# A change to a kernel

A Trainium2 kernel in raw Bass. Each change is traced through the code before it is run; then its result is given, and at the end why.

## The inputs

From the reference program:

~~~python
D_MODEL = 1024
BATCH = 1
SEQ = 256
DEPTH = 1
DEC_BATCH = 8
DEC_SEQ = 16
PAST_LEN = 256
CHUNK = 64
D_MIX = D_MODEL
GDN_HEADS = 4
GDN_HEAD_DIM = 128
GDN_WIDTH = GDN_HEADS * GDN_HEAD_DIM
QKV_CONV_WIDTH = 4
CONF_WIDTH = D_MIX - GDN_WIDTH
DW_CONV_WIDTH = 31
N_EXPERTS = 32
TOP_K = 4
D_EXPERT = 1024
SWIGLU_LIMIT = 7.0
SWIGLU_ALPHA = 1.702
MOE_BLOCK = 128
RMS_EPS = 1e-6
LN_EPS = 1e-5
L2_EPS = 1e-6
QKV_COLS = 3 * GDN_WIDTH
Z_COLS = GDN_WIDTH
BETA_COLS = GDN_HEADS
DECAY_COLS = GDN_HEADS
GLU_COLS = 2 * CONF_WIDTH
D_IN_PROJ = QKV_COLS + Z_COLS + BETA_COLS + DECAY_COLS + GLU_COLS
SPLITS = (QKV_COLS, QKV_COLS + Z_COLS, QKV_COLS + Z_COLS + BETA_COLS,
          QKV_COLS + Z_COLS + BETA_COLS + DECAY_COLS)
kernel_name = "hymba_gdn_conformer_moe_stream_step"
_drawn_inputs = setup_inputs
def setup_inputs(seed: int = 0) -> dict:
    key = jax.random.key(seed)
    ks = jax.random.split(key, 32)
    f32 = jnp.float32
    nrm = lambda k, shape, s: jax.random.normal(k, shape, f32) * s
    dt = jnp.exp(jax.random.uniform(ks[10], (DEPTH, GDN_HEADS), f32, np.log(1e-3), np.log(1e-1)))
    return {
        "x_prompt": nrm(ks[0], (BATCH, SEQ, D_MODEL), 1.0),
        "x_sample": nrm(ks[1], (DEC_BATCH, DEC_SEQ, D_MODEL), 1.0),
        "state_gdn": nrm(ks[2], (DEPTH, DEC_BATCH, GDN_HEADS, GDN_HEAD_DIM, GDN_HEAD_DIM), 0.1),
        "state_qkv_conv": nrm(ks[3], (DEPTH, DEC_BATCH, QKV_CONV_WIDTH - 1, QKV_COLS), 1.0),
        "state_dwconv": nrm(ks[4], (DEPTH, DEC_BATCH, DW_CONV_WIDTH - 1, CONF_WIDTH), 0.5),
        "norm_mix_g": 1.0 + nrm(ks[5], (DEPTH, D_MODEL), 0.02),
        "w_in": nrm(ks[6], (DEPTH, D_MODEL, D_IN_PROJ), D_MODEL ** -0.5),
        "w_conv_qkv": nrm(ks[7], (DEPTH, QKV_CONV_WIDTH, QKV_COLS), QKV_CONV_WIDTH ** -0.5),
        "a_log": jnp.log(jax.random.uniform(ks[8], (DEPTH, GDN_HEADS), f32, 1.0, 16.0)),
        "dt_bias": dt + jnp.log(-jnp.expm1(-dt)),
        "w_onorm": 1.0 + nrm(ks[9], (DEPTH, GDN_HEAD_DIM), 0.02),
        "b_glu": nrm(ks[11], (DEPTH, GLU_COLS), 0.02),
        "w_dw": nrm(ks[12], (DEPTH, DW_CONV_WIDTH, CONF_WIDTH), DW_CONV_WIDTH ** -0.5),
        "b_dw": nrm(ks[13], (DEPTH, CONF_WIDTH), 0.02),
        "ln_g": 1.0 + nrm(ks[14], (DEPTH, CONF_WIDTH), 0.02),
        "ln_b": nrm(ks[15], (DEPTH, CONF_WIDTH), 0.02),
        "w_out": nrm(ks[16], (DEPTH, D_MIX, D_MODEL), D_MIX ** -0.5),
        "norm_ffn_g": 1.0 + nrm(ks[17], (DEPTH, D_MODEL), 0.02),
        "w_router": nrm(ks[18], (DEPTH, D_MODEL, N_EXPERTS), D_MODEL ** -0.5),
        "b_router": nrm(ks[19], (DEPTH, N_EXPERTS), 0.01),
        "w_gate_up": nrm(ks[20], (DEPTH, N_EXPERTS, D_MODEL, 2 * D_EXPERT), D_MODEL ** -0.5),
        "b_gate_up": nrm(ks[21], (DEPTH, N_EXPERTS, 2 * D_EXPERT), 0.01),
        "w_down": nrm(ks[22], (DEPTH, N_EXPERTS, D_EXPERT, D_MODEL), D_EXPERT ** -0.5),
        "b_down": nrm(ks[23], (DEPTH, N_EXPERTS, D_MODEL), 0.01),
        "norm_final_g": 1.0 + nrm(ks[24], (D_MODEL,), 0.02),
    }
def setup_inputs(seed=0):
    import zlib
    import numpy as np
    out = dict(_drawn_inputs(seed))
    spreads = {}
    factors = {'b_gate_up': 8.0, 'b_down': 8.0, 'norm_final_g': 2.842}
    for name, (base, spread) in spreads.items():
        noise = np.random.default_rng([zlib.crc32(name.encode()), seed]).standard_normal(out[name].shape)
        drawn = base * np.exp(spread * noise) if base else spread * noise
        out[name] = __import__('jax').numpy.asarray(drawn.astype(out[name].dtype))
    for name, factor in factors.items():
        out[name] = (out[name] * factor).astype(out[name].dtype)
    return out
~~~

## The kernel

This version passes the check below. Parts that the changes do not touch are left out, as marked.

~~~python
from contextlib import ExitStack
import numpy as np
import concourse.bass as bass
from concourse import mybir
F32 = mybir.dt.float32
BF16 = mybir.dt.bfloat16
I32 = mybir.dt.int32
U32 = mybir.dt.uint32
ALU = mybir.AluOpType
ACT = mybir.ActivationFunctionType
AX_X = mybir.AxisListType.X
P = 128
D = 1024
KD = D // P
NT = 3
T = NT * P
TP = 256
NB, TS = 8, 16
H = 4
QW, DW = 4, 31
QC, CC = 12, 4
# ... lines 22 to 24 left out
NE, TOPK = 32, 4
F = 1024
BLK = 64
NX = (T * TOPK) // (BLK + 1)
NSLOT = 12
SLOT = 2 * F
RMS_EPS, LN_EPS, L2_EPS = 1e-6, 1e-5, 1e-6
LIMIT, ALPHA = 7.0, 1.702
NPAIR = NE // 2
# ... lines 34 to 41 left out
X_IOTA, X_BLK, X_SEL = 0, 64, 64 + NB
NXC = 64 + NB + NE + 1
# ... lines 44 to 49 left out
class Count:
    def __init__(self, sem):
        self.sem, self.n = sem, 0
    def inc(self, ins):
        self.n += 1
        ins.then_inc(self.sem, 1)
        return self.n
# ... lines 57 to 64 stand in the diff
        def sem(name):
            return ctx.enter_context(nc.semaphore(name))
        ring = sb("ring", [P, NSLOT * SLOT])
        mats = sb("mats", [P, (len(MATS) + 1) * P])
        cst = sb("cst", [P, NXC])
        par = sb("par", [P, NPARAM])
        win = sb("win", [P, 2 * KD * 512])
        hT = sb("hT", [P, KD * T])
        xt = sb("xt", [P, NT * D])
        qkvc = sb("qkvc", [P, QC * T])
        zs = sb("zs", [P, CC * T])
        cb = sb("cb", [P, CC * T])
# ... lines 77 to 80 left out
        gates_t = sb("gates_t", [P, 12 * 17])
        epst = sb("epst", [P, 12])
        bank = [ctx.enter_context(nc.psum_tensor(f"bank{i}", [P, 512], F32))[:, :] for i in range(8)]
        def mat(name):
            return mats[:, M[name] * P:(M[name] + 1) * P]
# ... lines 86 to 96 left out
        eg_ = scratch(T * H)
# ... lines 98 to 128 left out
        hq = cb[:, CC * NB * 30:CC * NB * 30 + QC * NB * 3].rearrange("p (c b j) -> p c b j", c=QC, b=NB)
        xt3 = xt[:].rearrange("p (n d) -> p n d", n=NT)
        gcol = [gates_t[:, 12 * i:12 * i + 12] for i in range(15)]
        (y_, ab_, e1_, l1_, bl_, beta, g_, gc, ec, bec, ed, ea, bk, rq, rk) = gcol
# ... lines 133 to 151 stand in the diff
        sm = [0]
        def srow(n):
            sm[0] += n
            assert sm[0] <= CC * T
            return small[:, sm[0] - n:sm[0]]
        wr = ust[:, 0:KD * NE].rearrange("p (k e) -> p k e", k=KD)
        lg = srow(NT * NE).rearrange("p (n e) -> p n e", n=NT)
# ... lines 159 to 193 stand in the diff
        s_ba_in, s_xt, s_gff, s_wr = sem("ba_in"), sem("x_in"), sem("gffn_in"), sem("router_in")
# ... lines 195 to 198 left out
        s_proj, s_evac = sem("proj_ready"), sem("proj_taken")
# ... lines 200 to 212 left out
        s_qg, s_t1, s_t1e = sem("q_decayed"), sem("stream_terms"), sem("stream_terms_taken")
# ... lines 214 to 242 stand in the diff
        s_ones, s_up, s_tap0, s_prd, s_padd = (sem(x) for x in (
# ... lines 244 to 246 left out
        JOBS = [("ga", 0), ("ga", 1), ("gb", 0), ("gb", 1), ("ga", 2), ("ga", 3), ("gb", 2), ("gb", 3)] + \
# ... lines 248 to 254 left out
        TILES = range(NT)
# ... lines 256 to 262 left out
                LT_AT[l_, n_] = k_
        N_STEPS = k_
        OUT_BANK = ((0, 4), (5, 6), (0, 4))
        LOGIT_BANK = (5, 6, 0)
        STATE_BANK = (1, 3, 4)
        def halves(x, l, which):
            return x.rearrange("p (g two s) -> p g two s", two=2, s=1 << l)[:, :, which]
        smp4 = s_smp.rearrange("p (b h v) -> p b h v", b=NB, h=H)
        k_only = [flat(vb_, 0), flat(vb_, 1), flat(vb_, 2), flat(kd_, 0), flat(kd_, 1), flat(kbe_, 0), flat(kbe_, 1),
                  flat(kd_, 2)]
        added = [qkvc[:, NT * D + 512 * i:NT * D + 512 * (i + 1)] for i in range(3)]
        def put_u(engine, c, done):
            engine.tensor_tensor(ux3[:, c, DW - 1:US], zs3[:, c, 0:TP], oT3[:, c, 0:TP], ALU.mult).then_inc(done, 1)
            engine.tensor_tensor(ux3[:, c, US:].rearrange("p (b e) -> p b e", b=NB)[:, :, DW - 1:],
                                 zs3[:, c, TP:].rearrange("p (b t) -> p b t", b=NB),
                                 oT3[:, c, TP:].rearrange("p (b t) -> p b t", b=NB), ALU.mult).then_inc(done, 1)
        block = ctx.enter_context(nc.Block())
        @block.sync
        def _(sp):
            sp.dma_start(hT3, xT.rearrange("(k p) t -> p k t", p=P)).then_inc(s_xT, 16)
            def load_win(i):
                c = CHUNKS[i]
                if i >= 2:
                    sp.wait_ge(s_proj, 4 * (i - 1))
# ... lines 287 to 299 left out
            for j in range(3):
                rows = braw[NE * j:NE * (j + 1), :]
# ... lines 302 to 317 left out
            def load_expert(ld, e, value):
                for i, r in enumerate(range(NSLOT) if value else FIRST_ORDER):
# ... lines 320 to 322 left out
                    if not value and s == 0:
                        ld.wait_ge(s_s, NB + 2)
# ... lines 325 to 339 left out
            sp.wait_ge(s_tabs, 1)
            n_extra = sp.value_load(tab[0:1, NX:NX + 1], min_val=0, max_val=NX)
            with sp.Fori(0, NX) as i:
                with sp.If(i < n_extra):
# ... lines 344 to 350 stand in the diff
        def _(pool):
            order = Count(s_pool)
            def link(ins):
                pool.wait_ge(s_pool, order.inc(ins))
            pool.memset(mat("ones"), 1.0).then_inc(s_ones, 1)
# ... lines 356 to 361 left out
            for c in range(CC):
                pool.tensor_copy(ux3[:, c, US:].rearrange("p (b e) -> p b e", b=NB)[:, :, 0:DW - 1],
                                 hu[:, c]).then_inc(s_ext, 1)
# ... lines 365 to 376 stand in the diff
                put_u(pool, c, s_up)
            for k in range(N_PROD):
# ... lines 379 to 384 left out
                pool.tensor_tensor(cb3[:, c], cb3[:, c], prod[k % 3], ALU.add).then_inc(s_padd, 1)
            pool.wait_ge(s_tail, 4)
            for i in range(2):
                pool.wait_ge(s_padd, N_PROD - 1 + i)
                pool.tensor_tensor(cb3[:, 2 + i], cb3[:, 2 + i], tail[:, i], ALU.add).then_inc(s_padd, 1)
# ... lines 390 to 427 left out
            for b in range(NB):
                pool.tensor_tensor(smp4[:, b], smp4[:, b],
                                   tile4(eg_, 2)[:, :, TS * b + TS - 1:TS * b + TS].to_broadcast([P, H, P]),
                                   ALU.mult).then_inc(s_dec, 1)
            pool.wait_ge(s_v, NT)
# ... lines 433 to 477 stand in the diff
            act.dma_start(mats[:, P:len(MATS) * P], consts[:, P:len(MATS) * P]).then_inc(s_cst, 16)
            act.dma_start(cst[:], consts[:, len(MATS) * P:]).then_inc(s_cst, 16)
            act.dma_start(cb[:, 0:CC * NB * 30], hist_u).then_inc(s_hist, 16)
            act.dma_start(cb[:, CC * NB * 30:CC * NB * 30 + QC * NB * 3], hist_q).then_inc(s_hist, 16)
            act.dma_start(s_smp.rearrange("p (b v) -> p b v", v=P),
                          state_gdn.rearrange("b h k v -> k (b h) v")).then_inc(s_state, 16)
            for n in TILES:
                src = x_prompt[n * P:(n + 1) * P, :] if n < 2 else x_sample
                act.dma_start(xt3[:, n, :], src).then_inc(s_xt, 16)
# ... lines 487 to 491 left out
            act.activation(rB, bank[4][:, 0:T], ACT.Sqrt, bias=epst[:, 0:1], scale=1.0 / D).then_inc(s_rt, 1)
            act.wait_ge(s_par, 16)
            def evac(j):
                kind, c = JOBS[j]
# ... lines 496 to 536 left out
            for j in range(JQ, JQ + QC):
# ... lines 538 to 550 left out
                if j == JZ - 2:
                    act.wait_ge(s_cn, 1)
                    act.activation(nrm24, bank[5][:, 96:96 + 2 * NT * H], ACT.Sqrt, bias=epst[:, 2:3]).then_inc(s_nroot, 1)
            assert made[0] >= N_PROD
            act.wait_ge(s_cs, 1)
            act.activation(ec, bank[5][:, 32:44], ACT.Exp).then_inc(s_cse, 1)
            act.activation(ed, bank[5][:, 64:76], ACT.Exp).then_inc(s_cse, 1)
            act.activation(gc, bank[5][:, 32:44], ACT.Copy).then_inc(s_cse, 1)
# ... lines 559 to 562 left out
            def copy_heads(dst, src, cols, n):
# ... lines 564 to 570 stand in the diff
                act.activation(flat(eg_, n), bank[bk0], ACT.Exp).then_inc(s_gBc, 1)
                act.wait_ge(s_dif, H * (n + 1))
                act.activation(flat(x_, n), flat(x_, n), ACT.Exp).then_inc(s_dT, 1)
# ... lines 574 to 578 left out
            for n in TILES:
                act.wait_ge(s_tr, n + 1)
                act.activation(flat(d_, n), bank[2 * n], ACT.Copy).then_inc(s_d1, 1)
            for l, ns in levels():
                for n in ns:
                    act.wait_ge(s_x, LT_AT[l, n])
                    act.activation(flat(x_, n), bank[2 * n], ACT.Copy).then_inc(s_xs, 1)
# ... lines 586 to 606 left out
            def out_root(n):
# ... lines 608 to 612 left out
                act.activation(y_[:, 0:H], ea[:, 4:8], ACT.Sqrt, bias=epst[:, 0:1], scale=1.0 / P).then_inc(s_ort, 1)
            def second_norm(n):
                act.wait_ge(s_x2, 2 * (n + 1))
                act.activation(h23[:, n], xt3[:, n], ACT.Square, accum_out=ssq[:, n:n + 1]).then_inc(s_x2q, 1)
                act.wait_ge(s_x2q, n + 1)
                act.activation(rr[:, n:n + 1], ssq[:, n:n + 1], ACT.Sqrt, bias=epst[:, 0:1], scale=1.0 / D).then_inc(s_x2r, 1)
            v_new(0)
            for n in (1, 2):
                act.wait_ge(s_wt, n)
                act.activation(flat(x_, n), bank[4 * (n - 1)], ACT.Copy, scale=-1.0).then_inc(s_wte, 1)
            out_root(0)
            act.wait_ge(s_t1, 1)
            for i in range(2):
                act.activation(lt_[:, 512 * i:512 * (i + 1)], bank[5 + i], ACT.Copy).then_inc(s_t1e, 1)
# ... lines 627 to 630 left out
            out_root(2)
# ... lines 632 to 650 stand in the diff
                if b >= 3:
                    act.wait_ge(s_smp_done, b - 2)
                act.activation(added[b % 3], bank[STATE_BANK[b % 3]], ACT.Copy).then_inc(s_sev, 1)
# ... lines 654 to 694 stand in the diff
        @block.vector
        def _(dve):
            order = Count(s_dve)
            def link(ins):
                dve.wait_ge(s_dve, order.inc(ins))
# ... lines 700 to 704 left out
            def conv(src, wide, dst, tiles, taps, w, bias, last, first=0, shift=0):
# ... lines 706 to 713 left out
                for j in range(first, taps):
                    for i, (c, at_tap, out) in enumerate(chains):
                        if j == first:
                            ins = dve.tensor_scalar(out, at_tap(j), w(j, c), bias(c) if bias else None, ALU.mult,
                                                    ALU.add if bias else ALU.bypass)
                        else:
                            dve.wait_ge(s_dve, done[i])
                            ins = dve.scalar_tensor_tensor(out, at_tap(j), w(j, c), out, ALU.mult, ALU.add)
# ... lines 722 to 786 left out
                dve.tensor_tensor(tile4(e_, n), mat4("ident"), tile4(e_, n), ALU.subtract).then_inc(s_e1, 1)
# ... lines 788 to 840 left out
            for h in range(H):
                last = dve.scalar_tensor_tensor(s_prm[:, h * P:(h + 1) * P], s_prm[:, h * P:(h + 1) * P],
# ... lines 843 to 858 left out
            iota = cst[:, X_IOTA:X_IOTA + BLK]
            def choose(n):
# ... lines 861 to 863 left out
                dve.tensor_scalar(nv0[:, n:n + 1], v8[:, n, 0:1], -1.0, None, ALU.mult).then_inc(s_gx, 1)
# ... lines 865 to 867 left out
                for j in range(1, TOPK):
                    ins = dve.scalar_tensor_tensor(mall[:, n], iota[:, 0:NE], if8[:, n, j:j + 1], mall[:, n],
                                                   ALU.is_equal, ALU.add)
                    if j < TOPK - 1:
                        link(ins)
# ... lines 873 to 882 stand in the diff
            h_turned(2)
            choose(1)
            choose(2)
            dve.wait_ge(s_pp, 1)
            places = bank[6][:, 0:NT * NE].rearrange("p (n e) -> p n e", n=NT)
# ... lines 888 to 912 stand in the diff
                link(dve.tensor_copy(cumA, nxb))
# ... lines 914 to 921 left out
                link(dve.tensor_scalar(ex, ex, float(NE - 1), None, ALU.min))
                link(dve.tensor_tensor(cmpx, cmpx, nxb.unsqueeze(1).to_broadcast([P, NX, NE]), ALU.mult))
                link(dve.tensor_reduce(stx, cmpx, AX_X, ALU.add))
                link(dve.tensor_tensor(off64, iota[:, 0:NX], stx, ALU.subtract))
# ... lines 926 to 1004 stand in the diff
                   .then_inc(s_acc, 1)
        @block.tensor
        def _(pe):
# ... lines 1008 to 1092 left out
                    mm = pe.transpose(bank[2 * n][:, h * P:(h + 1) * P], tile4(e_, n)[:, h], mat("ident"))
# ... lines 1094 to 1187 left out
                    mm = pe.transpose(bank[7][:, h * P:(h + 1) * P], tile4(at_, n)[:, h], mat("ident"))
                mm.then_inc(s_ot, 1)
            def state_of(b):
                pe.wait_ge(s_km, b + 1)
                if b >= 3:
                    pe.wait_ge(s_sev, b - 2)
                for h in range(H):
                    hs = slice(h * P, (h + 1) * P)
                    mm = pe.matmul(bank[STATE_BANK[b % 3]][:, hs], k_only[b][:, hs], flat(kbe_, 2)[:, hs],
                                   start=True, stop=True)
                mm.then_inc(s_s, 1)
# ... lines 1199 to 1249 left out
            pe.wait_ge(s_x2, 4)
# ... lines 1251 to 1255 left out
            pe.wait_ge(s_x2, 6)
# ... lines 1257 to 1259 left out
            for b in range(2, 5):
                state_of(b)
            pe.wait_ge(s_m, NT)
            for n in range(NT + 1):
                for m in range(min(n + 1, NT)):
# ... lines 1265 to 1290 stand in the diff
                                   bparts[0:3 * NE, columns + a * 512:columns + (a + 1) * 512], start=True, stop=False,
                                   skip_group_check=True)
            def expert(x, item):
                pe.wait_ge(s_sel, item + 1)
                bias_rows(x, bank[0], 0, False)
                bias_rows(x, bank[1], F, False)
                for k in range(KD):
                    pe.wait_ge(s_w[SLOT_OF[k]], item * 16 + 16)
                    for half in range(2):
                        for a in range(2):
                            c = SLOT_OF[k] * SLOT + half * F + a * 512
                            mm = pe.matmul(bank[half][a * BLK:(a + 1) * BLK], xTe[:, k, x * BLK:(x + 1) * BLK],
# ... lines 1303 to 1308 stand in the diff
                mm.then_inc(s_att, 1)
            def down(x, item, first):
                if not first:
                    pe.wait_ge(s_yc, item)
                bias_rows(x, bank[7], 2 * F, False)
                pe.wait_ge(s_atr, item + 1)
                for k in range(KD):
                    if k % 2 == 0:
                        pe.wait_ge(s_w[KD + k // 2], item * 16 + 16)
                    for a in range(2):
                        c = (KD + k // 2) * SLOT + (k % 2) * D + a * 512
                        mm = pe.matmul(bank[7][a * BLK:(a + 1) * BLK], actT[:, (k % 4) * P + (k // 4) * BLK:][:, 0:BLK],
                                       ring[:, c:c + 512], start=False, stop=(k == KD - 1), skip_group_check=True)
# ... lines 1322 to 1349 stand in the diff
def shape_constants():
    j, i = np.arange(P)[:, None], np.arange(P)[None, :]
    same = (j // TS) == (i // TS)
    mats = {"ident": j == i, "ones": (j >= 0) & (i >= 0), "incl_p": i >= j, "incl_s": (i >= j) & same, "later_p": j > i,
# ... lines 1354 to 1363 left out
def kernel(x_prompt, x_sample, state_gdn, state_qkv_conv, state_dwconv, norm_mix_g, w_in, w_conv_qkv, a_log, dt_bias,
# ... lines 1365 to 1372 left out
    def rows(a):
        return np.broadcast_to(np.asarray(a).reshape(1, -1), (P, np.asarray(a).size))
# ... lines 1375 to 1389 left out
    ins = [nc.dram_tensor(f"in_{n}", arrays[n].shape, F32, kind="ExternalInput").ap() for n in INPUTS]
# ... lines 1391 to 1399 left out
~~~

## The check

Each version is built for the chip and then run in the instruction-level simulator with its race detector on. The run must end, and the outputs must be finite and agree with the reference within bounds. A version can fail by a data race, a semaphore race, a deadlock, NaN or inf, wrong values, a read of memory that it has not written, or a refusal by the build. The simulator fills memory that was never written with NaN and refuses most reads of bytes that still belong to an earlier tile.

## Change 1, to the kernel above

~~~diff
--- before.py
+++ after.py
@@ -57,8 +57,6 @@
 def stream_step(nc, xT, x_prompt, x_sample, state_gdn, hist_q, hist_u, params, consts, w_in, w_out, g_ffn,
                 g_final, w_router, w_gate_up, b_gate_up, w_down, b_down,
                 y_out, sp_out, ss_out, q_state_out, u_state_out):
-    h2_dram = nc.dram_tensor("h2_rows", (T, D), F32, kind="Internal").ap()
-    y_dram = nc.dram_tensor("expert_rows", ((NE + NX) * BLK, D), F32, kind="Internal").ap()
     with ExitStack() as ctx:
         def sb(name, shape, dt=F32):
             return ctx.enter_context(nc.sbuf_tensor(name, shape, dt))
@@ -133,19 +131,16 @@
         nrm24 = gates_t[:, 12 * 15:12 * 17]
         h2 = qkvc[:, 0:NT * D]
         h23 = h2.rearrange("p (n d) -> p n d", n=NT)
-        xg = qkvc[:, NT * D:NT * D + D]
-        actT = qkvc[:, NT * D + D:NT * D + D + 512]
         at2 = [0]
         def wscratch(n):
             at2[0] += n
             assert at2[0] <= 2 * KD * 512
             return win[:, at2[0] - n:at2[0]]
-        hitf = wscratch(NT * NE * BLK // 2)
-        hit = hitf.bitcast(BF16).rearrange("p (n e s) -> p n e s", n=NT, e=NE)
-        hitx = hitf.bitcast(BF16)[:, 0:NT * NX * BLK].rearrange("p (n i s) -> p n i s", n=NT, i=NX)
+        hp = wscratch(NT * P).rearrange("p (n s) -> p n s", n=NT)
+        hg = wscratch(NT * P).rearrange("p (n s) -> p n s", n=NT)
+        gT = [[wscratch(T) for _ in range(2)] for _ in range(2)]
         xTe = wscratch(KD * P).rearrange("p (k s) -> p k s", k=KD)
-        g_s, l_s, sg_b, t_s, a_s = (wscratch(512) for _ in range(5))
-        y_s = [wscratch(512) for _ in range(2)]
+        g_s, l_s, sg_b, t_s, a_s, actT, y_s = (wscratch(512) for _ in range(7))
         braw = ring[:, 10 * SLOT:10 * SLOT + 3 * F]
         bparts = mats[:, 3 * P:3 * P + 3 * F // 2].bitcast(BF16)
         small = oT[:, :]
@@ -159,35 +154,22 @@
         v8 = srow(NT * 8).rearrange("p (n j) -> p n j", n=NT)
         i8 = srow(NT * 8).rearrange("p (n j) -> p n j", n=NT)
         if8 = srow(NT * 8).rearrange("p (n j) -> p n j", n=NT)
-        gate = srow(NT * TOPK).rearrange("p (n j) -> p n j", n=NT)
+        gate = srow(NT * NE).rearrange("p (n e) -> p n e", n=NT)
         gsum = srow(NT)
         nv0 = srow(NT)
         mall = srow(NT * NE).rearrange("p (n e) -> p n e", n=NT)
         pos = srow(NE * NT).rearrange("p (e n) -> p e n", n=NT)
-        posj = srow(NT * TOPK).rearrange("p (n j) -> p n j", n=NT)
-        rowi = srow(NT * TOPK).bitcast(I32).rearrange("p (n j) -> p n j", n=NT)
         cntB = srow(NE)
         nxb = srow(NE)
         cumA, cumB = srow(NE), srow(NE)
         cmpx = cb[:, 0:NX * NE].rearrange("p (i e) -> p i e", i=NX)
         ex = srow(NX)
         stx = srow(NX)
-        movej = srow(NT * TOPK).rearrange("p (n j) -> p n j", n=NT)
-        pick, pick2 = (x.rearrange("p (n j e) -> p n j e", n=NT, j=TOPK) for x in (
-            cb[:, NX * NE:NX * NE + NT * TOPK * NE], hT[:, 0:NT * TOPK * NE]))
         off64 = srow(NX)
         tab = srow(NX + 1).bitcast(I32)
-        idxf = srow(NPAIR)
-        idx = srow(NPAIR).bitcast(I32)
-        idx_cur = srow(1).bitcast(I32)
-        idxxf = srow(NX)
-        idxx = srow(NX).bitcast(I32)
-        posx = srow(NT * NX).rearrange("p (n i) -> p n i", n=NT)
-        item_pos = hT[:, 0:NX * NE].rearrange("p (i e) -> p i e", i=NX)
+        pcur = srow(NT)
         ssq = epst[:, 4:4 + NT]
-        tokf = srow(NT)
         sel_sb = srow(BLK).bitcast(BF16).rearrange("p (x s) -> p x s", x=2)
-        tok2 = srow(NT).bitcast(BF16).rearrange("p (n c) -> p n c", n=NT)
         rr = epst[:, 8:8 + NT]
         s_xT, s_cst, s_par, s_hist, s_state = (sem(x) for x in ("xT_in", "consts_in", "params_in", "hist_in", "state_in"))
         s_win = [sem(f"win_in{i}") for i in range(2)]
@@ -214,29 +196,27 @@
         s_o, s_osq, s_ort, s_on = sem("o_ready"), sem("o_squared"), sem("o_root"), sem("o_normed")
         s_ot, s_oTd = sem("o_turned"), sem("oT_ready")
         s_s, s_sd, s_km = sem("state_ready"), sem("state_taken"), sem("k_masked")
-        s_mix, s_x2, s_x2q, s_x2r, s_h2, s_h2st = (sem(x) for x in (
-            "mix_ready", "x2_ready", "x2_squared", "x2_root", "h2_ready", "h2_stored"))
+        s_mix, s_x2, s_x2q, s_x2r, s_h2 = (sem(x) for x in (
+            "mix_ready", "x2_ready", "x2_squared", "x2_root", "h2_ready"))
         s_h2t, s_h2te = sem("h2_turned"), sem("h2T_ready")
         s_lg, s_gx, s_ge = sem("logits_ready"), sem("gate_max"), sem("gate_exp")
-        s_m, s_pp, s_hit, s_id, s_idx = (sem(x) for x in (
-            "mask_ready", "places_ready", "hits_ready", "index_sums", "index_ready"))
+        s_m, s_pp, s_hp, s_hg = sem("mask_ready"), sem("places_ready"), sem("row_hits_ready"), sem("gate_hits_ready")
         s_tabs = sem("tables_ready")
         s_w = [sem(f"w_landed{i}") for i in range(NSLOT)]
         s_wu = sem("w_used")
-        s_icur, s_gat, s_xgt, s_xte = sem("index_cur"), sem("gathered"), sem("rows_turned"), sem("rowsT_ready")
+        s_xgt, s_xte = sem("rows_gathered"), sem("rowsT_ready")
+        s_gt, s_gtc, s_cmb, s_add = sem("gates_turned"), sem("gatesT_ready"), sem("rows_combined"), sem("rows_added")
         s_sel, s_gu, s_g, s_sig, s_act = (sem(x) for x in ("sel_ready", "gu_ready", "gate_clamped", "sig_ready", "act_ready"))
         s_att, s_atr, s_dn, s_yc = sem("act_turned"), sem("actT_ready"), sem("down_ready"), sem("y_copied")
-        s_ys = [sem(f"y_stored{i}") for i in range(2)]
-        s_hito, s_ido, s_idxo = sem("hits_extra"), sem("index_sums_extra"), sem("index_extra")
-        s_yg, s_acc = [sem(f"y_gathered{i}") for i in range(NT)], sem("y_ready")
+        s_acc = sem("y_ready")
+        s_pc = sem("places_extra")
         s_fin = sem("final_squared")
         s_frt = sem("final_root")
         s_stq = sem("states_out")
         s_yout = sem("y_out_stored")
         s_qsq = sem("qk_squared")
         s_cn, s_edk, s_bsplit = sem("lengths_squared"), sem("edges_scaled"), sem("bias_split")
-        s_zero, s_zeroed, s_row = sem("zeros_set"), sem("zero_rows_stored"), sem("rows_known")
-        s_go = sem("gather_may_go")
+        s_zero = sem("zeros_set")
         s_lin = sem("linear_ready")
         s_dve, s_pool = sem("vector_order"), sem("pool_order")
         s_dec, s_sev, s_smp_done = sem("states_decayed"), sem("state_gain_taken"), sem("sample_states_done")
@@ -344,7 +324,7 @@
                     ei = sp.value_load(tab[0:1, bass.ds(i, 1)], min_val=0, max_val=NE - 1)
                     load_expert(sp, ei, lambda s: i * NSLOT + (NE - 1) * NSLOT + s + 1)
             for n in TILES:
-                sp.wait_ge(s_acc, 2 * n + 2)
+                sp.wait_ge(s_acc, n + 1)
                 sp.dma_start(y_out[n * P:(n + 1) * P, :], xt3[:, n, :]).then_inc(s_yout, 16)
             sp.wait_ge(s_yout, 16 * NT)
         @block.gpsimd
@@ -365,12 +345,6 @@
             for c in range(QC):
                 pool.tensor_copy(qx3[:, c, QS:].rearrange("p (b e) -> p b e", b=NB)[:, :, 0:QW - 1],
                                  hq[:, c]).then_inc(s_ext, 1)
-            pool.memset(eg_[:, 0:D], 0.0).then_inc(s_zero, 1)
-            pool.wait_ge(s_zero, 1)
-            pool.wait_ge(s_proj, 2)
-            for i in range(0, NX * BLK, P):
-                m = min(P, NX * BLK - i)
-                pool.dma_start(y_dram[NE * BLK + i:NE * BLK + i + m, :], eg_[0:m, 0:D]).then_inc(s_zeroed, 16)
             pool.wait_ge(s_ext, 2 + CC + QC)
             for c in (2, 3):
                 pool.wait_ge(s_evac, CC + c + 1)
@@ -433,45 +407,18 @@
             for b in range(NB):
                 pool.tensor_scalar(k_only[b], flat(kd_, 2), cst[:, X_BLK + b:X_BLK + b + 1], None,
                                    ALU.mult).then_inc(s_km, 1)
+            pool.wait_ge(s_mix, 2 * NT)
+            for x in range(2):
+                for a in range(2):
+                    pool.memset(gT[x][a], 0.0).then_inc(s_zero, 1)
             pool.wait_ge(s_dec, NB)
             for b in range(NB):
                 pool.wait_ge(s_sev, b + 1)
                 pool.tensor_tensor(smp4[:, b], smp4[:, b], added[b % 3].rearrange("p (h v) -> p h v", h=H),
                                    ALU.add).then_inc(s_smp_done, 1)
-            pool.wait_ge(s_h2st, 16 * NT)
-            pool.wait_ge(s_idx, 1)
-            def gather(p, first):
-                if not first:
-                    pool.wait_ge(s_xgt, p)
-                pool.tensor_copy(idx_cur, idx[:, bass.ds(p, 1)]).then_inc(s_icur, 1)
-                pool.wait_ge(s_icur, p + 1)
-                pool.sem_inc(s_go, 1)
-                pool.indirect_dma_start(xg, None, h2_dram, bass.IndirectOffsetOnAxis(idx_cur, 0)).then_inc(s_gat, 16)
-            gather(0, True)
             pool.wait_ge(s_smp_done, NB)
             pool.dma_start(ss_out.rearrange("b h k v -> k (b h) v"),
                            s_smp.rearrange("p (b v) -> p b v", v=P)).then_inc(s_ssout, 16)
-            pool.wait_ge(s_idx, 2)
-            with pool.Fori(1, NPAIR) as p:
-                gather(p, False)
-            pool.wait_ge(s_idxo, 1)
-            n_extra = pool.value_load(tab[0:1, NX:NX + 1], min_val=0, max_val=NX)
-            with pool.Fori(0, NX) as i:
-                with pool.If(i < n_extra):
-                    pool.wait_ge(s_xgt, i + NPAIR)
-                    pool.tensor_copy(idx_cur[0:BLK], idxx[0:BLK, bass.ds(i, 1)]).then_inc(s_icur, 1)
-                    pool.wait_ge(s_icur, i + (NPAIR + 1))
-                    pool.sem_inc(s_go, 1)
-                    pool.indirect_dma_start(xg[0:BLK], None, h2_dram,
-                                            bass.IndirectOffsetOnAxis(idx_cur[0:BLK], 0)).then_inc(s_gat, 16)
-            pool.wait_ge(s_row, 1)
-            pool.wait_ge(s_ys[1], 32 * NPAIR)
-            pool.wait_ge(s_ys[0], n_extra * 32 + 32 * NPAIR)
-            pool.sem_inc(s_go, 1)
-            for n in TILES:
-                for j in range(TOPK):
-                    pool.indirect_dma_start(ring[:, (n * TOPK + j) * D:(n * TOPK + j + 1) * D], None, y_dram,
-                                            bass.IndirectOffsetOnAxis(rowi[:, n, j:j + 1], 0)).then_inc(s_yg[n], 16)
         @block.scalar
         def _(act):
             act.dma_start(par[:], params).then_inc(s_par, 16)
@@ -564,7 +511,6 @@
                 for h in range(H):
                     act.activation(dst[:, h], src[:, h * P:(h + 1) * P], ACT.Copy, scale=cols[:, H * n + h:H * n + h + 1])\
                        .then_inc(s_vke, 1)
-            act.wait_ge(s_zeroed, 16 * (-(-NX * BLK // P)))
             for n in TILES:
                 bk0 = 4 * (n % 2)
                 act.wait_ge(s_a1, n + 1)
@@ -632,19 +578,13 @@
             act.wait_ge(s_stq, 32)
             act.dma_start(wr, w_router.rearrange("(k p) e -> p k e", p=P)).then_inc(s_wr, 16)
             second_norm(1)
-            def h_stored(n):
-                act.wait_ge(s_h2, n + 1)
-                act.dma_start(h2_dram[n * P:(n + 1) * P, :], h23[:, n, :]).then_inc(s_h2st, 16)
             def h_first(n):
                 act.wait_ge(s_h2t, 2 * n + 1)
                 act.activation(hT3[:, 0:4, n * P:(n + 1) * P], bank[2].rearrange("p (k t) -> p k t", k=4),
                                ACT.Copy).then_inc(s_h2te, 1)
-            h_stored(0)
             h_first(0)
-            h_stored(1)
             second_norm(2)
             h_first(1)
-            h_stored(2)
             h_first(2)
             for b in range(NB):
                 act.wait_ge(s_s, 3 + b)
@@ -654,41 +594,44 @@
             act.dma_start(gff[:, :], g_final.partition_broadcast(P)).then_inc(s_gfin, 16)
             act.wait_ge(s_gx, NT)
             for n in TILES:
-                act.activation(gate[:, n], v8[:, n, 0:TOPK], ACT.Exp, bias=nv0[:, n:n + 1],
-                               accum_out=gsum[:, n:n + 1]).then_inc(s_ge, 1)
-            def rows_t(turned):
-                act.wait_ge(s_xgt, turned)
+                act.activation(gate[:, n], lg[:, n], ACT.Exp, bias=nv0[:, n:n + 1]).then_inc(s_ge, 1)
+            def gates_t(item, x):
+                act.wait_ge(s_gt, item + 1)
+                for a in range(2):
+                    act.activation(gT[x][a][a * BLK:(a + 1) * BLK], bank[6][a * BLK:(a + 1) * BLK, 0:T], ACT.Copy)\
+                       .then_inc(s_gtc, 1)
+            def rows_t(call):
+                act.wait_ge(s_xgt, call + 1)
                 act.activation(xTe[:, 4:8, :], bank[5].rearrange("p (k s) -> p k s", k=4), ACT.Copy).then_inc(s_xte, 1)
             def sigmoid(item):
                 act.wait_ge(s_g, item + 1)
                 act.activation(sg_b, g_s, ACT.Sigmoid, scale=ALPHA).then_inc(s_sig, 1)
-            def rows_out(item, x, row):
+            def rows_out(item):
                 act.wait_ge(s_dn, item + 1)
-                act.activation(y_s[x], bank[7], ACT.Copy).then_inc(s_yc, 1)
-                act.wait_ge(s_yc, item + 1)
-                for a in range(2):
-                    act.dma_start(y_dram[bass.ds(row, BLK), a * 512:(a + 1) * 512],
-                                  y_s[x][a * BLK:(a + 1) * BLK]).then_inc(s_ys[x], 16)
-            def pair(p, first):
-                rows_t(p + 1)
+                act.activation(y_s, bank[7], ACT.Copy).then_inc(s_yc, 1)
+            def pair(p, last):
                 for x in range(2):
+                    gates_t(2 * p + x, x)
                     sigmoid(2 * p + x)
-                    if not first:
-                        act.wait_ge(s_ys[x], 32 * p)
-                    rows_out(2 * p + x, x, p * (2 * BLK) + x * BLK)
-            pair(0, True)
-            with act.Fori(1, NPAIR) as p:
+                    if x == 1 and not last:
+                        rows_t(p + 1)
+                    rows_out(2 * p + x)
+            rows_t(0)
+            act.wait_ge(s_zero, 4)
+            pair(0, False)
+            with act.Fori(1, NPAIR - 1) as p:
                 pair(p, False)
+            pair(NPAIR - 1, True)
             act.wait_ge(s_tabs, 1)
             n_extra = act.value_load(tab[0:1, NX:NX + 1], min_val=0, max_val=NX)
             with act.Fori(0, NX) as i:
                 with act.If(i < n_extra):
-                    rows_t(i + (NPAIR + 1))
+                    rows_t(i + NPAIR)
+                    gates_t(i + NE, 0)
                     sigmoid(i + NE)
-                    act.wait_ge(s_ys[0], i * 32 + 32 * NPAIR)
-                    rows_out(i + NE, 0, i * BLK + NE * BLK)
+                    rows_out(i + NE)
+            act.wait_ge(s_add, n_extra * 6 + 6 * NE)
             for n in TILES:
-                act.wait_ge(s_acc, 2 * n + 1)
                 act.activation(h23[:, n], xt3[:, n], ACT.Square, accum_out=ssq[:, n:n + 1]).then_inc(s_fin, 1)
                 act.wait_ge(s_fin, n + 1)
                 act.activation(rr[:, n:n + 1], ssq[:, n:n + 1], ACT.Sqrt, bias=epst[:, 0:1], scale=1.0 / D).then_inc(s_frt, 1)
@@ -873,10 +816,6 @@
                     else:
                         ins.then_inc(s_m, 1)
             residual(2)
-            for n in TILES:
-                order.inc(dve.memset(tok2[:, n, 0:1], float(P * n)))
-                order.inc(dve.tensor_copy(tok2[:, n, 1:2], cst[:, X_SEL + NE:X_SEL + NE + 1]))
-            dve.wait_ge(s_dve, order.n)
             h_turned(1)
             h_rows(2)
             choose(0)
@@ -888,25 +827,26 @@
             pos_n = pos.rearrange("p e n -> p n e")
             link(dve.scalar_tensor_tensor(pos_n, places, 1.0, mall, ALU.add, ALU.mult))
             link(dve.tensor_scalar(pos_n, pos_n, -1.0, None, ALU.add))
-            dve.tensor_tensor(hit[:, :, 0:2], pos_n[:, :, 0:2].unsqueeze(3).to_broadcast([P, NT, 2, BLK]),
-                              iota.unsqueeze(1).unsqueeze(1).to_broadcast([P, NT, 2, BLK]), ALU.is_equal).then_inc(s_hit, 1)
+            def row_hits(p):
+                dve.tensor_tensor(hp.rearrange("p n (x s) -> p n x s", x=2),
+                                  pos_n[:, :, bass.ds(2 * p, 2)].unsqueeze(3).to_broadcast([P, NT, 2, BLK]),
+                                  iota.unsqueeze(1).unsqueeze(1).to_broadcast([P, NT, 2, BLK]), ALU.is_equal).then_inc(s_hp, 1)
+            iota2 = iota.unsqueeze(1).to_broadcast([P, 2, BLK])
+            def gate_hits(place, e):
+                for n in TILES:
+                    dve.tensor_scalar(hg[:, n].rearrange("p (a s) -> p a s", a=2), iota2, place(n),
+                                      gate[:, n, bass.ds(e, 1)], ALU.is_equal, ALU.mult).then_inc(s_hg, 1)
+            def place_of(e):
+                return lambda n: pos[:, bass.ds(e, 1), n]
+            row_hits(0)
             link(dve.tensor_copy(cntB, bank[6][:, NT * NE:(NT + 1) * NE]))
-            ids = bank[0][:, 0:2 * NPAIR].rearrange("p (q c) -> p q c", c=2)
-            def indices(part, q, r):
-                dve.wait_ge(s_id, part)
-                link(dve.tensor_copy(idxf[:, q:r], ids[:, q:r, 0]))
-                dve.tensor_tensor(idx[:, q:r], idxf[:, q:r], ids[:, q:r, 1], ALU.add).then_inc(s_idx, 1)
-            for n in TILES:
-                dve.tensor_tensor(hit[:, n, 2:], pos[:, 2:, n].unsqueeze(2).to_broadcast([P, NE - 2, BLK]),
-                                  iota.unsqueeze(1).to_broadcast([P, NE - 2, BLK]), ALU.is_equal).then_inc(s_hit, 1)
-                if n == 0:
-                    indices(1, 0, 1)
-            indices(2, 1, NPAIR)
+            dve.wait_ge(s_ge, NT)
+            link(dve.tensor_tensor(gate, gate, mall, ALU.mult))
+            link(dve.tensor_reduce(gsum, gate, AX_X, ALU.add))
+            link(dve.reciprocal(gsum, gsum))
+            link(dve.tensor_tensor(gate, gate, gsum.unsqueeze(2).to_broadcast([P, NT, NE]), ALU.mult))
+            gate_hits(place_of(0), 0)
             def tables():
-                dve.wait_ge(s_ge, NT)
-                link(dve.reciprocal(gsum, gsum))
-                for n in TILES:
-                    link(dve.tensor_scalar(gate[:, n], gate[:, n], gsum[:, n:n + 1], None, ALU.mult))
                 link(dve.tensor_scalar(nxb, cntB, float(BLK), None, ALU.is_gt))
                 for b in range(2, T // BLK):
                     link(dve.scalar_tensor_tensor(nxb, cntB, float(BLK * b), nxb, ALU.is_gt, ALU.add))
@@ -926,79 +866,84 @@
                 link(dve.tensor_scalar(off64, off64, 1.0, float(BLK), ALU.add, ALU.mult))
                 link(dve.tensor_copy(tab[:, 0:NX], ex))
                 dve.tensor_copy(tab[:, NX:NX + 1], a[:, NE - 1:NE]).then_inc(s_tabs, 1)
-                link(dve.tensor_tensor(b, a, nxb, ALU.subtract))
-                link(dve.tensor_tensor(b, b, iota[:, 0:NE], ALU.subtract))
-                link(dve.tensor_scalar(b, b, float(NE - 1), float(BLK), ALU.add, ALU.mult))
-                four = [P, NT, TOPK, NE]
-                link(dve.tensor_tensor(pick, iota[:, 0:NE].unsqueeze(1).unsqueeze(1).to_broadcast(four),
-                                       if8[:, :, 0:TOPK].unsqueeze(3).to_broadcast(four), ALU.is_equal))
-                link(dve.tensor_tensor(pick2, pick, pos.rearrange("p e n -> p n e").unsqueeze(2).to_broadcast(four),
-                                       ALU.mult))
-                link(dve.tensor_reduce(posj, pick2, AX_X, ALU.add))
-                link(dve.tensor_tensor(pick2, pick, b.unsqueeze(1).unsqueeze(1).to_broadcast(four), ALU.mult))
-                link(dve.tensor_reduce(movej, pick2, AX_X, ALU.add))
-                link(dve.scalar_tensor_tensor(movej, posj, float(BLK), movej, ALU.is_ge, ALU.mult))
-                link(dve.tensor_tensor(posj, posj, movej, ALU.add))
-                dve.scalar_tensor_tensor(rowi, if8[:, :, 0:TOPK], float(BLK), posj, ALU.mult, ALU.add).then_inc(s_row, 1)
-            def item_slots():
-                link(dve.tensor_tensor(cmpx, iota[:, 0:NE].unsqueeze(1).to_broadcast([P, NX, NE]),
-                                       ex.unsqueeze(2).to_broadcast([P, NX, NE]), ALU.is_equal))
-                for n in TILES:
-                    link(dve.tensor_tensor(item_pos, cmpx, pos[:, :, n].unsqueeze(1).to_broadcast([P, NX, NE]), ALU.mult))
-                    link(dve.tensor_reduce(posx[:, n], item_pos, AX_X, ALU.add))
-                    link(dve.tensor_tensor(posx[:, n], posx[:, n], off64, ALU.subtract))
-                    dve.tensor_tensor(hitx[:, n], posx[:, n].unsqueeze(2).to_broadcast([P, NX, BLK]),
-                                      iota.unsqueeze(1).to_broadcast([P, NX, BLK]), ALU.is_equal).then_inc(s_hito, 1)
-            def rows_t(turned):
-                dve.wait_ge(s_xgt, turned)
+            def rows_t(call):
+                dve.wait_ge(s_xgt, call + 1)
                 dve.tensor_copy(xTe[:, 0:4, :], bank[4].rearrange("p (k s) -> p k s", k=4)).then_inc(s_xte, 1)
             def select(x, e):
                 dve.tensor_scalar(sel_sb[0:3 * NE, x], mat("ones")[0:3 * NE, 0:BLK],
                                   cst[0:3 * NE, bass.ds(e + X_SEL, 1)], None, ALU.mult).then_inc(s_sel, 1)
-            def expert(item):
+            def add(m, o):
+                n, a = divmod(o, 2)
+                dve.wait_ge(s_cmb, m * 6 + (o + 1))
+                dve.tensor_tensor(xt3[:, n, a * 512:(a + 1) * 512], xt3[:, n, a * 512:(a + 1) * 512], bank[2 + o % 2],
+                                  ALU.add).then_inc(s_add, 1)
+            def clamp(item):
                 dve.wait_ge(s_gu, item + 1)
                 dve.tensor_scalar(g_s, bank[0], LIMIT, None, ALU.min).then_inc(s_g, 1)
                 dve.tensor_scalar(l_s, bank[1], -LIMIT, LIMIT, ALU.max, ALU.min).then_inc(s_lin, 1)
+            def swiglu(item):
                 dve.wait_ge(s_sig, item + 1)
                 dve.wait_ge(s_g, item + 1)
                 dve.tensor_tensor(t_s, g_s, sg_b, ALU.mult).then_inc(s_lin, 1)
                 dve.wait_ge(s_lin, item * 2 + 2)
                 dve.scalar_tensor_tensor(a_s, l_s, 1.0, t_s, ALU.add, ALU.mult).then_inc(s_act, 1)
+            def turned(item):
                 dve.wait_ge(s_att, item + 1)
                 dve.tensor_copy(actT, bank[6]).then_inc(s_atr, 1)
-            def pair(p, between=None):
-                rows_t(p + 1)
+            def pair(p, first, last, between=None):
                 for x in range(2):
-                    select(x, 2 * p + x)
-                for x in range(2):
-                    expert(2 * p + x)
+                    item = 2 * p + x
+                    alone = first and x == 0
+                    if not (last and x == 1):
+                        if not alone:
+                            dve.wait_ge(s_dn, item)
+                        select(1 - x, item + 1)
+                        dve.wait_ge(s_gt, item + 1)
+                        gate_hits(place_of(item + 1), item + 1)
+                    if x == 0 and not last:
+                        dve.wait_ge(s_xgt, p + 1)
+                        row_hits(p + 1)
+                    clamp(item)
+                    if not alone:
+                        add(item - 1, 0)
+                    swiglu(item)
+                    if not alone:
+                        add(item - 1, 1)
+                    if x == 1 and not last:
+                        rows_t(p + 1)
+                    turned(item)
+                    if not alone:
+                        for o in range(2, 6):
+                            add(item - 1, o)
                     if x == 0 and between:
                         between()
-            pair(0, tables)
-            pair(1, item_slots)
-            dve.wait_ge(s_ido, 1)
-            ids_x = bank[2][0:BLK, 0:2 * NX].rearrange("p (i c) -> p i c", c=2)
-            link(dve.tensor_copy(idxxf[0:BLK], ids_x[:, :, 0]))
-            dve.tensor_tensor(idxx[0:BLK], idxxf[0:BLK], ids_x[:, :, 1], ALU.add).then_inc(s_idxo, 1)
-            with dve.Fori(2, NPAIR) as p:
-                pair(p)
+            rows_t(0)
+            select(0, 0)
+            pair(0, True, False, tables)
+            with dve.Fori(1, NPAIR - 1) as p:
+                pair(p, False, False)
+            pair(NPAIR - 1, False, True)
+            for o in range(6):
+                add(NE - 1, o)
             n_extra = dve.value_load(tab[0:1, NX:NX + 1], min_val=0, max_val=NX)
             with dve.Fori(0, NX) as i:
                 with dve.If(i < n_extra):
                     e = dve.value_load(tab[0:1, bass.ds(i, 1)], min_val=0, max_val=NE - 1)
-                    rows_t(i + (NPAIR + 1))
+                    dve.tensor_scalar(pcur, pos[:, bass.ds(e, 1), :].rearrange("p a n -> p (a n)"),
+                                      off64[:, bass.ds(i, 1)], None, ALU.subtract).then_inc(s_pc, 1)
+                    dve.wait_ge(s_pc, i + 1)
+                    dve.tensor_tensor(hp[:, :, 0:BLK], pcur.unsqueeze(2).to_broadcast([P, NT, BLK]),
+                                      iota.unsqueeze(1).to_broadcast([P, NT, BLK]), ALU.is_equal).then_inc(s_hp, 1)
+                    gate_hits(lambda n: pcur[:, n:n + 1], e)
                     select(0, e)
-                    expert(i + NE)
+                    rows_t(i + NPAIR)
+                    clamp(i + NE)
+                    swiglu(i + NE)
+                    turned(i + NE)
+                    for o in range(6):
+                        add(i + NE, o)
             dve.wait_ge(s_gfin, 16)
             for n in TILES:
-                dve.wait_ge(s_yg[n], 16 * TOPK)
-                for j in range(TOPK):
-                    row = ring[:, (n * TOPK + j) * D:(n * TOPK + j + 1) * D]
-                    ins = dve.scalar_tensor_tensor(xt3[:, n], row, gate[:, n, j:j + 1], xt3[:, n], ALU.mult, ALU.add)
-                    if j < TOPK - 1:
-                        link(ins)
-                    else:
-                        ins.then_inc(s_acc, 1)
                 dve.wait_ge(s_frt, n + 1)
                 link(dve.reciprocal(rr[:, n:n + 1], rr[:, n:n + 1]))
                 dve.scalar_tensor_tensor(xt3[:, n], xt3[:, n], rr[:, n:n + 1], gff[:, :], ALU.mult, ALU.mult)\
@@ -1265,26 +1210,27 @@
                     mm = pe.matmul(bank[6][:, n * NE:(n + 1) * NE], mat("strict" if m == n else "ones"), mall[:, m],
                                    start=(m == 0), stop=(m == min(n, NT - 1)))
             mm.then_inc(s_pp, 1)
-            state_of(5)
-            def slot_ids(q):
+            for b in range(5, NB):
+                state_of(b)
+            def rows(call, width):
+                pe.wait_ge(s_hp, call + 1)
+                for k in range(KD):
+                    for n in TILES:
+                        mm = pe.matmul(bank[4 + k // 4][:, (k % 4) * P:(k % 4) * P + width],
+                                       h23[:, n, k * P:(k + 1) * P], hp[:, n, 0:width], start=(n == 0), stop=(n == NT - 1))
+                mm.then_inc(s_xgt, 1)
+            def turn_gates(item):
+                pe.wait_ge(s_hg, item * NT + NT)
                 for n in TILES:
-                    mm = pe.matmul(bank[0][:, 2 * q:2 * q + 2], hit[:, n, 2 * q:2 * q + 2, :].rearrange("p e s -> p (e s)"),
-                                   tok2[:, n, :], start=(n == 0), stop=(n == NT - 1))
-                return mm
-            pe.wait_ge(s_hit, 1)
-            slot_ids(0).then_inc(s_id, 1)
-            state_of(6)
-            state_of(7)
-            pe.wait_ge(s_hit, 1 + NT)
-            for q in range(1, NPAIR):
-                mm = slot_ids(q)
-            mm.then_inc(s_id, 1)
-            def turn_rows(item):
-                pe.wait_ge(s_gat, item * 16 + 16)
-                for k in range(KD):
-                    mm = pe.transpose(bank[4 + k // 4][:, (k % 4) * P:(k % 4 + 1) * P], xg[:, k * P:(k + 1) * P], mat("ident"))
-                mm.then_inc(s_xgt, 1)
-                pe.wait_ge(s_xte, item * 2 + 2)
+                    mm = pe.transpose(bank[6][:, n * P:(n + 1) * P], hg[:, n], mat("ident"))
+                mm.then_inc(s_gt, 1)
+            def combine(m, o, x, free):
+                n, a = divmod(o, 2)
+                if o == 0:
+                    pe.wait_ge(s_yc, m + 1)
+                if not free:
+                    pe.wait_ge(s_add, m * 6 + (o - 1))
+                pe.matmul(bank[2 + o % 2], gT[x][a][:, n * P:(n + 1) * P], y_s, start=True, stop=True).then_inc(s_cmb, 1)
             def bias_rows(x, out, columns, close):
                 for a in range(2):
                     mm = pe.matmul(out[a * BLK:(a + 1) * BLK], sel_sb[0:3 * NE, x, :],
@@ -1303,6 +1249,8 @@
                                            ring[:, c:c + 512], start=False, stop=(k == KD - 1), skip_group_check=True)
                     mm.then_inc(s_wu, 1)
                 pe.drain().then_inc(s_gu, 1)
+            def turn_act(item):
+                pe.wait_ge(s_gtc, item * 2 + 2)
                 pe.wait_ge(s_act, item + 1)
                 for j in range(4):
                     mm = pe.transpose(bank[6][:, j * P:(j + 1) * P], a_s[:, j * P:(j + 1) * P], mat("ident"))
@@ -1322,28 +1270,45 @@
                     if k % 2 == 1:
                         mm.then_inc(s_wu, 1)
                 pe.drain().then_inc(s_dn, 1)
-            def pair(p, first):
-                turn_rows(p)
+            def pair(p, first, last):
                 for x in range(2):
-                    expert(x, 2 * p + x)
-                    down(x, 2 * p + x, first and x == 0)
-            pair(0, True)
-            pair(1, False)
-            pe.wait_ge(s_hito, NT)
-            for i in range(NX):
-                for n in TILES:
-                    mm = pe.matmul(bank[2][0:BLK, 2 * i:2 * i + 2], hitx[:, n, i, :], tok2[:, n, :],
-                                   start=(n == 0), stop=(n == NT - 1))
-            mm.then_inc(s_ido, 1)
-            with pe.Fori(2, NPAIR) as p:
-                pair(p, False)
+                    item = 2 * p + x
+                    alone = first and x == 0
+                    if not alone:
+                        pe.wait_ge(s_atr, item)
+                    turn_gates(item)
+                    if x == 0:
+                        pe.wait_ge(s_xte, p * 2 + 2)
+                    expert(x, item)
+                    if not alone:
+                        for o in range(2):
+                            combine(item - 1, o, 1 - x, first and x == 1)
+                    if x == 1 and not last:
+                        rows(p + 1, P)
+                    turn_act(item)
+                    if not alone:
+                        for o in range(2, 6):
+                            combine(item - 1, o, 1 - x, False)
+                    down(x, item, alone)
+            rows(0, P)
+            pair(0, True, False)
+            with pe.Fori(1, NPAIR - 1) as p:
+                pair(p, False, False)
+            pair(NPAIR - 1, False, True)
+            for o in range(6):
+                combine(NE - 1, o, 1, False)
             pe.wait_ge(s_tabs, 1)
             n_extra = pe.value_load(tab[0:1, NX:NX + 1], min_val=0, max_val=NX)
             with pe.Fori(0, NX) as i:
                 with pe.If(i < n_extra):
-                    turn_rows(i + NPAIR)
+                    rows(i + NPAIR, BLK)
+                    turn_gates(i + NE)
+                    pe.wait_ge(s_xte, i * 2 + (NPAIR * 2 + 2))
                     expert(0, i + NE)
+                    turn_act(i + NE)
                     down(0, i + NE, False)
+                    for o in range(6):
+                        combine(i + NE, o, 0, False)
 INPUTS = ["xT", "x_prompt", "x_sample", "state_gdn", "hist_q", "hist_u", "params", "consts", "w_in", "w_out", "g_ffn",
           "g_final", "w_router", "w_gate_up", "b_gate_up", "w_down", "b_down"]
 OUTPUTS = {"y": (T, D), "sp": (H, P, P), "ss": (NB, H, P, P), "q_state": (P, QC * 9 * 3), "u_state": (P, CC * 9 * 30)}
~~~

### Trace

1. The hunks in order.
   - DRAM `h2_dram` and `y_dram` go.
   - `xg`, `hit` and the second `y_s` go; `win` gets `hp`, `hg`, four `gT`, `xTe` and seven 512-column rows. `actT` moves to `win`.
   - `small`: `gate` grows to NT*NE and `pcur` is new; the index rows go.
   - Semaphores: `s_hp, s_hg, s_gt, s_gtc, s_cmb, s_add, s_pc` in; gather and store semaphores out. sync waits `s_acc` n+1.
   - Pool: the zero-row DMAs and all gathers go; four memsets of `gT` come.
   - ACT: `s_zeroed` and `h_stored` go; `gates_t` is new, and `rows_t` moves.
   - DVE: `row_hits`, `gate_hits`, `add`, and `expert` split into `clamp`/`swiglu`/`turned`.
   - PE: `rows` fills banks 4 and 5, `turn_gates` bank 6, `combine` banks 2 and 3.

2. Space. `win` has 2*8*512 = 8192 columns. The new sum is 384 + 384 + 4*384 + 1024 + 7*512 = 6912, so the assert holds. In `small`, `gate` adds 84 columns and `pcur` 3. The removals are 12*3 + 16*2 + 1 + 5*23 + 3 + 3 = 190, so it shrinks.

3. `gT` zeros. Pool writes after `pool.wait_ge(s_mix, 2 * NT)`, before ACT's `act.wait_ge(s_zero, 4)`. The removed `s_zero` use was the only other printed increment, so 4 is exact. ACT writes only rows a*64..a*64+63 of `gT[x][a]`; the other half stays 0, so `combine` contracts just the half of `y_s` that holds column half a. The arrangement of `y_s` (partitions a*64.., columns a*512..) agrees with the old store.

4. `hg` and bank 6. `gate_hits(0)` brings `s_hg` to 3; `turn_gates(0)` waits 3. At item 15, 16 calls have given 48, which matches 15*3+3. At extra i = 0 the count is 33*3 = 99 = 32*3+3. A rewrite of `hg` waits `s_gt, item + 1`. Bank 6: PE waits `s_atr, item` before the gate transposes, and `turn_act` waits `s_gtc, item * 2 + 2`, which the two ACT copies meet. For item 0, DVE's reads of places and counts precede `gate_hits(0)`. In the extras, `down` of the previous item already waited `s_atr`.

5. Banks 2 and 3 in steady state. `combine(m, o)` waits `s_add, m * 6 + (o - 1)`. For m = 1, o = 0 that is 5: adds 0..4 of item 0, and o = 4 was the last on bank 2. For o = 1 it is 6. For m = 31, o = 2 it is 187, the add of o = 0. ACT's final wait, `n_extra * 6 + 6 * NE`, agrees.

6. Could `y_s`, `gT` or `actT` be overwritten early? `rows_out(item)` waits `s_dn` item+1, and PE issues all six combines of item-1 before `down(item)`. The Trainium skill's TensorE page says MATMULs start and complete in program order, so those reads are done. `gT[x]` for item follows `s_gt`, behind `combine(item-2)`. `actT` is rewritten after `s_att` item+1, behind `down(item-1)`. `sel_sb[1-x]` is rewritten after `s_dn, item`. None stays open.

7. Does the interleave deadlock? In pair 0, x = 1, PE runs `expert(1)`, combines 0 and 1 (needing `s_yc` 1), `rows(1)`, `turn_act(1)`. ACT gave `s_yc` 1 in `rows_out(0)`, before `gates_t(1)`. DVE runs clamp, add 0, swiglu, add 1, `rows_t(1)`, turned, adds 2..5. ACT runs sigmoid, `rows_t(1)`, `rows_out(1)`. `combine(0,2)` waits one add, already issued. `down(1)` waits `s_atr` 2, given before adds 2..5. No cycle appears. For p = 15, x = 1 the row work is skipped on all three engines alike.

8. `rows` counts. `row_hits(0)` gives `s_hp` 1; call p needs p+1, and extras need 17+i, given by the `pcur` write's follower. `s_xte` is 2 per call: `p * 2 + 2`, then `i*2 + 34`. `row_hits(p+1)` waits `s_xgt` p+1 before rewriting `hp`. Banks 4 and 5 in later calls are ordered by the `s_xte` wait before `expert`.

9. The first call: who last used banks 4 and 5? `STATE_BANK = (1, 3, 4)`, so `state_of(5)` writes bank 4, `state_of(6)` bank 1, `state_of(7)` bank 3. ACT reads each with `act.activation(added[b % 3], bank[STATE_BANK[b % 3]], ACT.Copy).then_inc(s_sev, 1)`. PE then goes straight to `rows(0, P)`, which writes `bank[4 + k // 4]`, bank 4 first. What says that ACT has taken state 5, i.e. `s_sev` at 6?
   - `state_of(7)` waits `s_sev, b - 2` = 5: states 0..4 only.
   - `rows` waits only `s_hp, 1`.

10. Does `s_hp` 1 carry the order indirectly? `row_hits(0)` follows `dve.wait_ge(s_pp, 1)`, which PE raises before `state_of(5)`. Between that wait and `row_hits(0)` only `pos` work runs; the first DVE wait on ACT behind the state loop is `s_ge`, after `row_hits(0)`. So `s_hp` 1 can arrive before state 5 even exists. `s_km` 8 comes from pool ahead of its adds, so it does not help. ACT's copy of state 5 also waits `s_smp_done` 3, so it may run late.

11. What ordered this before? `turn_rows(0)` waited `s_gat` 16, and pool issued `gather(0, True)` behind the loop `pool.wait_ge(s_sev, b + 1)` for all eight b. The removed gather held the only wait. Old `slot_ids` used bank 0 and needed none. With it gone, PE writes bank 4 while ACT may read it, over the same columns and all partitions. The Trainium skill's PSUM page says hardware does not arbitrate between a TensorE write and a ScalarE read on one bank and quadrant, and the reader mostly gets wrong data.

12. Banks 1 and 3. `expert(0)` writes bank 1 after `s_xte` 2, one of whose increments is ACT's `rows_t(0)`, issued after all eight state copies and ending after them on a strict FIFO. Bank 3 is written later still. Only bank 4 is exposed. Bank 5 was last a logit bank, read by DVE before the mask.

13. Gates. `exp(lg - max)` masked by `mall` and normalised by its sum equals the old top-4 softmax. `link` orders each pass, and `gate_hits(0)` follows the last.

14. Forecast: counts, space and the steady loop hold. The fault is the first `rows(0, P)` into bank 4 with ACT's read of state 5 unordered. It lies before any output, and no printed wait closes it, so the race detector should report a data race on that PSUM bank.

Verdict before the run: it fails with a data race (chance of passing: 7 in 100).

### Result

The version failed with a data race.

~~~text
PsumBankConflict: PSUM bank conflict (core 0): PE WRITE(bank4) and the earlier Activation READ(bank4) both use PSUM bank 4, partitions 0-31, and nothing orders them: the earlier instruction is Activation instruction #273 and engine PE is only synchronized with Activation instructions through #272.
Prior Instruction I-1090 : ACT Activation wait:S[sample_states_done]>=3 out=[dt.float32@qkvc_set+4096:[[4608, 128], [1, 512]]] in=[dt.float32@bank4_set:[[512, 128], [1, 512]], 0, 1, 0] func=ActivationFunctionType.Copy  update:S[state_gain_taken]++1
Current Instruction I-3492 :  PE Matmult wait:S[row_hits_ready]>=1 out=[dt.float32@bank4_set:[[512, 128], [1, 128]]] in=[dt.float32@win_set:[[8192, 128], [1, 128]], dt.float32@qkvc_set:[[4608, 128], [1, 128]]] start_tensor_calc=True stop_tensor_calc=False tile_size=(128, 128) tile_position=(0, 0) 
~~~

## Trying a fix

Steps 9 to 11 found this. The current instruction, PE's Matmult behind `row_hits_ready` 1, starts `rows(0, P)` in bank4; the prior Activation copy behind `sample_states_done` 3 is state 5's. The repair must make PE wait on `s_sev`: 6 covers that copy, and `NB` restores the order the gather carried.

~~~diff
--- before.py
+++ after.py
@@ -1291,4 +1291,5 @@
                             combine(item - 1, o, 1 - x, False)
                     down(x, item, alone)
+            pe.wait_ge(s_sev, NB)
             rows(0, P)
             pair(0, True, False)
~~~

ACT raises `s_sev` once per state copy, so `NB` places all reads of banks 1, 3 and 4 before PE's first row matmul. PE has issued all eight states by then, and neither ACT's copies nor pool's adds need `rows`, so no cycle appears. The remaining risk is a fault hidden behind this one in the item pipeline or its runtime loop; the recounted waits on `s_add`, `s_hg`, `s_hp` and `s_xte` hold. Chance of passing: 84 in 100.

The patched version passed the check.

The pass confirms that the added wait closes the bank 4 race with the new counts and interleave in place; the patched version was not run on a chip. It cures the fault and keeps the change, but `NB` asks more than bank 4 needs, giving up overlap of the first rows with two later copies. "The repair must make PE wait" is too narrow: a DVE wait for `s_sev` 6 before `row_hits(0)` would also order it.

## Why change 1 failed

The deciding rule is the Trainium skill's PSUM page: TensorE and ScalarE must not use one bank and quadrant at once. Before the change, `turn_rows(0)` was protected through `s_gat`, since Pool issued that gather behind its eight `s_sev` waits. The page says hardware does not arbitrate, raises `PSUM_COLLISION`, and a colliding reader mostly gets wrong data, so a chip run that overlaps them is harmed.

The trace in hindsight. The forecast was right, by the right cause; steps 9 to 11 decided it.

Step 14 says the fault "lies before any output". ACT already passes `act.wait_ge(s_stq, 32)`, on the semaphore named `states_out`, before the state copies. The DMAs behind it are left out, but the name and count suggest that two state stores had finished earlier.

Step 4's sentence that a rewrite of `hg` waits `s_gt` holds for the pairs only. In the extras `gate_hits` has no such wait, and the order comes from DVE's `s_cmb` waits in `add` for the item before, whose combines PE issues after that item's `turn_gates`. The counts in steps 2, 4, 5 and 8 recount correctly. The pass supports the new counts and the interleave in the simulator. Step 12's claim that banks 1 and 3 were already ordered by `s_xte` was not run alone, since the patched version adds a full `s_sev` wait ahead of them. Its remark on bank 5 rests partly on left-out lines.

To carry over. When a stage is removed from between two engines, list every wait its issuing queue had passed, and check that the first new write to each reused buffer still follows the last access to it by another engine. For PSUM, check this by bank and quadrant.
